# A change to a kernel

A Trainium2 kernel in Tile for eight cores. Each change is traced through the code before it is run; then its result is given, and at the end why.

## The inputs

From the reference program:

~~~python
D_MODEL = 1024
BATCH = 1
SEQ = 256
DEPTH = 1
HEAD_DIM = 64
MOBA_HEADS = D_MODEL // 128
MOBA_WIDTH = MOBA_HEADS * HEAD_DIM
DIFF_HEADS = D_MODEL // 256
DIFF_QK_WIDTH = DIFF_HEADS * 2 * HEAD_DIM
DIFF_VDIM = 2 * HEAD_DIM
DIFF_WIDTH = DIFF_HEADS * DIFF_VDIM
MIX_WIDTH = MOBA_WIDTH + DIFF_WIDTH
IN_WIDTH = 4 * MOBA_WIDTH + 2 * DIFF_QK_WIDTH + 2 * DIFF_WIDTH
MOBA_BLOCK = 256
MOBA_TOPK = 3
MOBA_QCHUNK = 32
DIFF_QBLOCK = 128
NORM_EPS = 1e-6
NEG_INF = -1e30
kernel_name = "hymba_moba_diffattn_alibi_block"
_drawn_inputs = setup_float32
def setup_float32(seed: int = 0) -> dict:
    key = jax.random.key(0)
    ks = jax.random.split(key, 13)
    f32 = jnp.float32
    nrm = lambda k, shape: jax.random.normal(k, shape, dtype=f32)
    return {
        "x": nrm(ks[0], (BATCH, SEQ, D_MODEL)),
        "norm_g": 1.0 + 0.02 * nrm(ks[1], (DEPTH, D_MODEL)),
        "w_in": nrm(ks[2], (DEPTH, D_MODEL, IN_WIDTH)) * D_MODEL ** -0.5,
        "moba_q_norm": 1.0 + 0.02 * nrm(ks[3], (DEPTH, HEAD_DIM)),
        "moba_k_norm": 1.0 + 0.02 * nrm(ks[4], (DEPTH, HEAD_DIM)),
        "diff_q_norm": 1.0 + 0.02 * nrm(ks[5], (DEPTH, HEAD_DIM)),
        "diff_k_norm": 1.0 + 0.02 * nrm(ks[6], (DEPTH, HEAD_DIM)),
        "lambda_q1": 0.1 * nrm(ks[7], (DEPTH, HEAD_DIM)),
        "lambda_k1": 0.1 * nrm(ks[8], (DEPTH, HEAD_DIM)),
        "lambda_q2": 0.1 * nrm(ks[9], (DEPTH, HEAD_DIM)),
        "lambda_k2": 0.1 * nrm(ks[10], (DEPTH, HEAD_DIM)),
        "diff_subln": 1.0 + 0.02 * nrm(ks[11], (DEPTH, DIFF_VDIM)),
        "w_out": nrm(ks[12], (DEPTH, MIX_WIDTH, D_MODEL)) * MIX_WIDTH ** -0.5,
    }
def setup_float32(seed=0):
    import zlib
    import numpy as np
    out = dict(_drawn_inputs(seed))
    spreads = {}
    factors = {'norm_g': 4.009,
     'moba_q_norm': 8.0,
     'moba_k_norm': 8.0,
     'diff_q_norm': 8.0,
     'diff_k_norm': 8.0,
     'lambda_q1': 25.992,
     'lambda_k1': 40.624,
     'lambda_q2': 21.78,
     'lambda_k2': 32.977,
     'diff_subln': 24.467}
    for name, (base, spread) in spreads.items():
        noise = np.random.default_rng([zlib.crc32(name.encode()), seed]).standard_normal(out[name].shape)
        drawn = base * np.exp(spread * noise) if base else spread * noise
        out[name] = __import__('jax').numpy.asarray(drawn.astype(out[name].dtype))
    for name, factor in factors.items():
        out[name] = (out[name] * factor).astype(out[name].dtype)
    return out
def setup_inputs():
    return {k: jnp.asarray(v).astype(jnp.bfloat16) for k, v in setup_float32(0).items()}
~~~

## The kernel

This version passes the check below.

~~~python
import ml_dtypes
import numpy as np
import concourse.bass as bass
from concourse import mybir
BF = mybir.dt.bfloat16
F16 = mybir.dt.float16
F32 = mybir.dt.float32
F32R = mybir.dt.float32r
ALU = mybir.AluOpType
ACT = mybir.ActivationFunctionType
AX = mybir.AxisListType
ET = mybir.EngineType
GROUPS = [list(range(8))]
EPS = 1e-6
LAMBDA_INIT = 0.2
NEG = -1e30
WS = 16.0
def input_shard_spec():
    return {
        "w_in": (None, None, "core_a"),
        "w_out": (None, None, ("core_a", "core_b", "hbm")),
    }
def _core_table():
    rows = np.zeros((8, 128, 8), np.float32)
    for i in range(8):
        f, j = divmod(i, 4)
        if f == 0:
            s0, s1 = 2.0 ** -(2 * j + 1), 2.0 ** -(2 * j + 2)
        else:
            s0 = s1 = 2.0 ** (-2.0 * (j + 1))
        rows[i, :, 0] = f
        rows[i, :, 1] = 1 - f
        rows[i, :, 2] = s0
        rows[i, :, 3] = s1
        rows[i, :, 4] = f / 128.0
        rows[i, :, 5] = f * EPS + (1 - f)
        rows[i, :, 6] = (1 - f) * (1.0 + LAMBDA_INIT)
    return rows
def _ones_table():
    return np.repeat(np.repeat(_core_table()[:, :1, 4:5], 128, 1), 128, 2).astype(ml_dtypes.bfloat16)
def kernel(tc, ins, outs):
    nc = tc.nc
    table = nc.inline_tensor(_core_table(), name="core_table")
    ones_t = nc.inline_tensor(_ones_table(), name="ones_table")
    with (
        tc.sbuf_pool(name="sb", bufs=1) as sb,
        tc.psum_pool(name="ps", bufs=1) as ps,
        tc.manual_schedule(engines={ET.PE, ET.Activation, ET.DVE, ET.SP, ET.Pool}),
    ):
        _body(tc, nc, ins, outs, table, ones_t, sb, ps)
def _body(tc, nc, ins, outs, table, ones_t, sb, ps):
    x, w_in, w_out, out = ins["x"], ins["w_in"], ins["w_out"], outs[0]
    V, S, P, T = nc.vector, nc.scalar, nc.gpsimd, nc.tensor
    S.preload_act_table_set("natural_log_exp_and_others")
    x_sb = sb.tile([128, 2, 1024], BF, name="x_sb")
    for t in range(2):
        nc.sync.dma_start(out=x_sb[:, t, :], in_=x[0, t * 128:(t + 1) * 128, :])
    g8 = sb.tile([128, 8], BF, name="g8")
    nc.sync.dma_start(out=g8[:], in_=ins["norm_g"][0].rearrange("(p c) -> p c", c=8))
    lamv = sb.tile([128, 4, 64], BF, name="lamv")
    pid_a = S.partition_id()
    j_a = S.snap(pid_a % 4)
    pid_s = nc.sync.partition_id()
    j_s = nc.sync.snap(pid_s % 4)
    wv = w_in[0].rearrange("(p c) (s j e) -> p c s j e", c=8, s=4, j=4)
    wqk = sb.tile([128, 2, 8, 128], BF, name="wqk")
    wvg = sb.tile([128, 2, 8, 128], BF, name="wvg")
    def load_w(eng, j, s, dst, a=0, b=8):
        eng.dma_start(out=dst[:, a:b, :], in_=wv[:, a:b, s, bass.ds(j, 1), :].rearrange("p c o e -> p c (o e)"))
    for a in (0, 4):
        load_w(S, j_a, 1, wqk[:, 1, :, :], a, a + 4)
    for a in (0, 4):
        load_w(nc.sync, j_s, 0, wqk[:, 0, :, :], a, a + 4)
    ct = sb.tile([128, 8], F32, name="ct")
    nc.sync.dma_start(out=ct[:], in_=table[bass.ds(pid_s, 1), :, :].rearrange("o p k -> (o p) k"))
    for r, nm_ in enumerate(("lambda_q1", "lambda_k1", "lambda_q2", "lambda_k2")):
        nc.sync.dma_start(out=lamv[:, r, :], in_=ins[nm_][:, :].to_broadcast([128, 64]))
    for sl, d in ((3, 1), (2, 0)):
        for a in (0, 4):
            load_w(nc.sync, j_s, sl, wvg[:, d, :, :], a, a + 4)
    wo = sb.tile([128, 8, 128], BF, name="wo")
    ones = sb.tile([128, 128], BF, name="ones")
    nc.sync.dma_start(out=ones[:], in_=ones_t[bass.ds(pid_s, 1), :, :].rearrange("o p k -> (o p) k"))
    for a, b in ((0, 3), (3, 6), (6, 8)):
        nc.sync.dma_start(out=wo[:, a:b, :], in_=w_out[0, a * 128:b * 128, :].rearrange("(r p) e -> p r e", p=128))
    zero = sb.tile([128, 128], BF, name="zero")
    V.memset(zero[:], 0.0)
    rows = sb.tile([128, 128], BF, name="rows")
    V.memset(rows[:], 0.0)
    zwide = sb.tile([128, 512], BF, name="zwide")
    P.memset(zwide[:], 0.0)
    blk = sb.tile([128, 128], BF, name="blk")
    V.memset(blk[:], 0.0)
    V.memset(blk[0:64, 0:64], 1.0)
    V.memset(blk[64:128, 64:128], 1.0)
    one1 = sb.tile([128, 128], BF, name="one1")
    V.memset(one1[:], 1.0)
    pid_v = V.partition_id()
    o32 = sb.tile([128, 128], BF, name="o32")
    V.memset(o32[:], 1.0 / 32.0)
    ident = sb.tile([128, 128], F16, name="ident")
    P.memset(ident[:], 1.0)
    P.affine_select(out=ident[:], in_=ident[:], pattern=[[-1, 128]], compare_op=ALU.is_equal, fill=0.0, base=0, channel_multiplier=1)
    identb = sb.tile([128, 128], BF, name="identb")
    V.tensor_copy(identb[:], ident[:])
    for r, nm_ in enumerate(("moba_q_norm", "moba_k_norm", "diff_q_norm", "diff_k_norm")):
        P.dma_start(out=rows[r:r + 1, :].rearrange("o (h d) -> o h d", h=2), in_=ins[nm_][:, :].unsqueeze(1).to_broadcast([1, 2, 64]))
    P.dma_start(out=rows[4:5, :], in_=ins["diff_subln"][:, :])
    dist = sb.tile([128, 256], BF, name="dist")
    P.iota(dist[:], pattern=[[1, 256]], base=-128, channel_multiplier=-1, allow_small_or_imprecise_dtypes=True)
    P.affine_select(out=dist[:, 128:256], in_=dist[:, 128:256], pattern=[[-1, 128]], compare_op=ALU.is_ge, fill=NEG, base=0, channel_multiplier=1)
    slope = sb.tile([128, 2, 128], F16, name="slope")
    lj = sb.tile([128, 2, 64], F32, name="lj")
    ld = sb.tile([128, 2], F32, name="ld")
    le = sb.tile([128, 2], F32, name="le")
    lv = lamv[:].rearrange("p (h o) d -> p h o d", o=2)
    warm_ps = ps.tile([128, 128], F32, name="warm_ps", tag="E")
    def warm(n):
        for _ in range(n):
            T.matmul(warm_ps[:], zero[:], zero[:], start=True, stop=True)
    warm(22)
    sp = sb.tile([128, 2, 2], F32, name="sp")
    ms = sb.tile([128, 2], F32, name="ms")
    junk = sb.tile([128, 2, 1024], BF, name="junk")
    rstd = sb.tile([128, 2], F32, name="rstd")
    epsd = sb.tile([128, 2, 128], BF, name="epsd")
    xT = sb.tile([128, 8, 256], BF, name="xT")
    xg = sb.tile([128, 8, 256], BF, name="xg")
    xa_ps = [ps.tile([128, 4, 128], BF, name=f"xa_ps{t}", tag=f"A{t}") for t in range(2)]
    xb_ps = [ps.tile([128, 4, 128], BF, name=f"xb_ps{t}", tag=f"B{t}") for t in range(2)]
    g8f = sb.tile([128, 8], F32, name="g8f")
    g8w = sb.tile([128, 8], F32, name="g8w")
    wqkg = sb.tile([128, 2, 8, 128], F16, name="wqkg")
    TS = (slice(0, 128), slice(128, 256))
    CUT = (512, 560)
    def sumsq_act(t):
        S.activation(junk[:, t, 0:CUT[t]], x_sb[:, t, 0:CUT[t]], ACT.Square, scale=1.0 / 32.0, accum_out=sp[:, t, 0:1])
    def sumsq_dve(t):
        V.scalar_tensor_tensor(out=junk[:, t, CUT[t]:1024], in0=x_sb[:, t, CUT[t]:1024], scalar=1.0 / 1024.0, in1=x_sb[:, t, CUT[t]:1024],
                               op0=ALU.mult, op1=ALU.mult, accum_out=sp[:, t, 1:2])
    def x_transpose(t):
        xv = x_sb[:, t, :].rearrange("p (d c) -> p c d", c=8)
        for c in range(8):
            T.transpose((xa_ps if c < 4 else xb_ps)[t][:, c % 4, :], xv[:, c, :], identb[:])
    def w_act(s, c):
        S.activation(wqkg[:, s, c, :], wqk[:, s, c, :], ACT.Copy, scale=g8w[:, c:c + 1])
    def w_dve(s, c):
        V.tensor_scalar(out=wqkg[:, s, c, :], in0=wqk[:, s, c, :], scalar1=g8w[:, c:c + 1], scalar2=None, op0=ALU.mult)
    def w_pool(s, c):
        P.tensor_scalar(out=wqkg[:, s, c, :], in0=wqk[:, s, c, :], scalar1=g8w[:, c:c + 1], scalar2=1.0, op0=ALU.mult, op1=ALU.mult)
    def xg_act(c):
        S.activation(xg[:, c, :], xT[:, c, :], ACT.Copy, scale=g8f[:, c:c + 1])
    def xg_dve(c):
        V.tensor_scalar(out=xg[:, c, :], in0=xT[:, c, :], scalar1=g8f[:, c:c + 1], scalar2=None, op0=ALU.mult)
    def xg_pool(c):
        P.tensor_scalar(out=xg[:, c, :], in0=xT[:, c, :], scalar1=g8f[:, c:c + 1], scalar2=1.0, op0=ALU.mult, op1=ALU.mult)
    x_transpose(0)
    x_transpose(1)
    sumsq_act(0)
    sumsq_dve(0)
    V.tensor_scalar(out=g8w[:], in0=g8[:], scalar1=WS, scalar2=None, op0=ALU.mult)
    V.tensor_copy(g8f[:], g8[:])
    S.copy(xT[:, 0:4, TS[0]], xa_ps[0][:])
    V.tensor_copy(xT[:, 4:8, TS[0]], xb_ps[0][:])
    sumsq_act(1)
    sumsq_dve(1)
    S.copy(xT[:, 0:4, TS[1]], xa_ps[1][:])
    V.tensor_copy(xT[:, 4:8, TS[1]], xb_ps[1][:])
    w_pool(1, 0)
    w_pool(1, 1)
    w_dve(1, 2)
    w_dve(1, 3)
    w_pool(1, 4)
    w_act(1, 7)
    xg_act(0)
    w_dve(1, 5)
    V.scalar_tensor_tensor(out=ms[:], in0=sp[:, :, 0], scalar=EPS, in1=sp[:, :, 1], op0=ALU.add, op1=ALU.add)
    w_dve(1, 6)
    xg_pool(2)
    w_pool(0, 0)
    w_act(0, 1)
    for t in range(2):
        V.tensor_scalar(out=epsd[:, t, :], in0=identb[:], scalar1=ms[:, t:t + 1], scalar2=64.0 * EPS * WS * WS, op0=ALU.mult, op1=ALU.mult)
    w_dve(0, 2)
    w_dve(0, 3)
    small_ps = ps.tile([128, 5], F32, name="small_ps", tag="A1")
    k_ps = ps.tile([128, 256], F32, name="k_ps", tag="C")
    q_ps = [ps.tile([128, 128], F32, name=f"q_ps{t}", tag=f"B{t}") for t in range(2)]
    ssk_ps = ps.tile([128, 256], F32, name="ssk_ps", tag="A0")
    ssq_ps = [ps.tile([128, 128], F32, name=f"ssq_ps{t}", tag="DW"[t]) for t in range(2)]
    ssk, ssq = ssk_ps[:], (ssq_ps[0][:], ssq_ps[1][:])
    KORDER = (0, 1, 2, 3, 4, 7, 5, 6)
    QORDER = (2, 3, 1, 0, 6, 5, 7, 4)
    def proj_q(t, a, b):
        for c in QORDER[a:b]:
            T.matmul(q_ps[t][:], wqkg[:, 0, c, :], xT[:, c, TS[t]], start=(c == QORDER[0]), stop=(c == QORDER[-1]))
    def add_eps(dst, src):
        T.matmul(dst, one1[:], src, start=True, stop=False)
    s_ps = [[None, None], [None, None]]
    p_sb = [sb.tile([128, 2, 128 * (t + 1)], F16, name=f"p_sb{t}") for t in range(2)]
    def score_bias(t, c):
        s_ps[t][c] = ps.tile([128, 128 * (t + 1)], F32, name=f"s_ps{t}{c}", tag=("A1", "D", "W", "A0")[2 * t + c])
        T.matmul(s_ps[t][c][:], slope[:, c, :], dist[:, 128 - t * 128:256], start=True, stop=False)
    def score(t, c):
        kn = 128 * (t + 1)
        T.matmul(s_ps[t][c][:], qT[c * 64:(c + 1) * 64, TS[t]], kT[c * 64:(c + 1) * 64, 0:kn], start=False, stop=True)
    XORDER = (2, 0, 1, 7, 3, 4, 6, 5)
    def proj_v(t, a=0, b=8):
        for c in XORDER[a:b]:
            T.matmul(v_ps[t][:], xg[:, c, TS[t]], wvg[:, 0, c, :], start=(c == XORDER[0]), stop=(c == XORDER[-1]))
    cols = sb.tile([128, 5], F32, name="cols")
    gains = sb.tile([128, 4], F32, name="gains")
    gqk = sb.tile([128, 1], F32, name="gqk")
    hgain = sb.tile([128, 1], F32, name="hgain")
    sq = sb.tile([128, 2, 256], BF, name="sq")
    rs = sb.tile([128, 2, 256], F32, name="rs")
    kT = sb.tile([128, 256], F16, name="kT")
    qT = sb.tile([128, 256], F16, name="qT")
    nlam = sb.tile([128, 1], F32, name="nlam")
    inv = sb.tile([128, 1], F32, name="inv")
    al = sb.tile([128, 2], F32, name="al")
    oeps = sb.tile([128, 1], F32, name="oeps")
    identa = sb.tile([128, 2, 128], F16, name="identa")
    for c in KORDER:
        T.matmul(k_ps[:], wqkg[:, 1, c, :], xT[:, c, :], start=(c == KORDER[0]), stop=(c == KORDER[-1]))
    S.activation(sq[:, 1, :], k_ps[:], ACT.Square)
    add_eps(ssk, epsd[:])
    for t in range(2):
        add_eps(ssq[t], epsd[:, t, :])
    proj_q(0, 0, 4)
    proj_q(1, 0, 4)
    T.matmul(ssk, blk[:], sq[:, 1, :], start=False, stop=True)
    w_pool(0, 4)
    w_act(0, 5)
    S.activation(rstd[:], ms[:], ACT.Ln)
    S.activation(rstd[:], rstd[:], ACT.Exp, scale=-0.5)
    w_dve(0, 6)
    w_dve(0, 7)
    proj_q(0, 4, 8)
    T.matmul(small_ps[:, 0:5], rows[:], ident[:, 0:5], start=True, stop=True)
    proj_q(1, 4, 8)
    xr = sb.tile([128, 2, 128], BF, name="xr")
    xg_dve(1)
    V.scalar_tensor_tensor(out=lj[:], in0=lv[:, :, 0, :], scalar=ct[:, 0:1], in1=lv[:, :, 1, :], op0=ALU.mult, op1=ALU.mult)
    V.reduce_sum(ld[:], lj[:], axis=AX.X)
    V.tensor_copy(cols[:], small_ps[:, 0:5])
    xg_dve(7)
    V.scalar_tensor_tensor(out=gains[:, 0:1], in0=cols[:, 0:1], scalar=ct[:, 1:2], in1=cols[:, 1:2], op0=ALU.mult, op1=ALU.mult)
    V.scalar_tensor_tensor(out=gains[:, 1:2], in0=cols[:, 2:3], scalar=ct[:, 0:1], in1=cols[:, 3:4], op0=ALU.mult, op1=ALU.mult)
    for c in range(2):
        P.tensor_scalar(out=slope[:, c, :], in0=ident[:], scalar1=ct[:, 2 + c:3 + c], scalar2=1.0, op0=ALU.mult, op1=ALU.mult)
    rd = sb.tile([128, 2, 128], F16, name="rd")
    rb_ps = ps.tile([128, 256], F32, name="rb_ps", tag="E")
    rb = sb.tile([128, 256], F32, name="rb")
    for t in range(2):
        P.tensor_scalar(out=rd[:, t, :], in0=identb[:], scalar1=rstd[:, t:t + 1], scalar2=32.0, op0=ALU.mult, op1=ALU.mult)
    for c in (3, 4, 6):
        xg_pool(c)
    def ln_q(t):
        T.matmul(ssq[t], blk[:], sq[:, 0, TS[t]], start=False, stop=True)
        S.activation(rs[:, 0, TS[t]], ssq[t], ACT.Ln)
    def exp_q(t):
        S.activation(rs[:, 0, TS[t]], rs[:, 0, TS[t]], ACT.Exp, scale=-0.5)
    S.activation(rs[:, 1, :], ssk, ACT.Ln, scale=1.0 / 64.0)
    S.activation(sq[:, 0, TS[0]], q_ps[0][:], ACT.Square)
    S.activation(le[:], ld[:], ACT.Exp)
    S.activation(sq[:, 0, TS[1]], q_ps[1][:], ACT.Square)
    V.tensor_tensor(out=gqk[:], in0=gains[:, 0:1], in1=gains[:, 1:2], op=ALU.add)
    V.tensor_scalar(out=nlam[:], in0=le[:, 1:2], scalar1=le[:, 0:1], scalar2=-LAMBDA_INIT, op0=ALU.subtract, op1=ALU.add)
    V.tensor_scalar(out=inv[:], in0=nlam[:], scalar1=-1.0, scalar2=1.0, op0=ALU.mult, op1=ALU.max)
    S.activation(rs[:, 1, :], rs[:, 1, :], ACT.Exp, scale=-0.5)
    ln_q(0)
    ln_q(1)
    for t in range(2):
        exp_q(t)
    score_bias(0, 0)
    score_bias(1, 1)
    score_bias(0, 1)
    score_bias(1, 0)
    T.matmul(rb_ps[:], o32[:], rd[:], start=True, stop=True)
    V.scalar_tensor_tensor(out=kT[:], in0=k_ps[:], scalar=gqk[:, 0:1], in1=rs[:, 1, :], op0=ALU.mult, op1=ALU.mult)
    V.tensor_tensor(out=inv[:], in0=inv[:], in1=nlam[:], op=ALU.max)
    V.tensor_tensor(out=qT[:, TS[0]], in0=q_ps[0][:], in1=rs[:, 0, TS[0]], op=ALU.mult)
    V.tensor_tensor(out=qT[:, TS[1]], in0=q_ps[1][:], in1=rs[:, 0, TS[1]], op=ALU.mult)
    V.reciprocal(al[:, 0:1], inv[:])
    S.copy(rb[:], rb_ps[:])
    xg_act(5)
    v_ps = [ps.tile([128, 128], F32, name=f"v_ps{t}", tag=("E", "B1")[t]) for t in range(2)]
    for t, c in ((0, 0), (0, 1), (1, 0), (1, 1)):
        score(t, c)
    vs = sb.tile([128, 2, 258], BF, name="vs")
    vs_own = vs[:].rearrange("p t (h x) -> p t h x", x=129)[:, :, :, 0:128:2]
    vs_other = vs[:, :, 1:255].rearrange("p t (h x) -> p t h x", x=127)[:, :, :, 0:127:2]
    def v_own(t):
        src = v_ps[t][:].rearrange("p (h e) -> p h e", h=2)
        if t == 0:
            S.activation(vs_own[:, t], src, ACT.Copy, scale=rstd[:, t:t + 1])
        else:
            V.tensor_scalar(out=vs_own[:, t], in0=src, scalar1=rstd[:, t:t + 1], scalar2=None, op0=ALU.mult)
    def v_other(t):
        P.tensor_scalar(out=vs_other[:, t], in0=vs_own[:, t], scalar1=ct[:, 0:1], scalar2=1.0, op0=ALU.mult, op1=ALU.mult)
    nm = sb.tile([128, 2, 2], F32, name="nm")
    rsum = sb.tile([128, 2, 2], F32, name="rsum")
    dg = sb.tile([128, 2, 2, 128], F16, name="dg")
    def row_max(t, c):
        V.tensor_reduce(out=nm[:, t, c:c + 1], in_=s_ps[t][c][:], axis=AX.X, op=ALU.max, negate=True)
    def exp(t, c):
        S.activation(p_sb[t][:, c, :], s_ps[t][c][:], ACT.Exp, bias=nm[:, t, c:c + 1], accum_out=rsum[:, t, c:c + 1])
    def recip(t, c):
        V.reciprocal(rsum[:, t, c:c + 1], rsum[:, t, c:c + 1])
    def diagonal(t, c):
        if t == 0:
            P.tensor_scalar(out=dg[:, t, c, :], in0=identa[:, c, :], scalar1=rsum[:, t, c:c + 1], scalar2=1.0, op0=ALU.mult, op1=ALU.mult)
        else:
            V.tensor_scalar(out=dg[:, t, c, :], in0=identa[:, c, :], scalar1=rsum[:, t, c:c + 1], scalar2=None, op0=ALU.mult)
    pT0_ps = ps.tile([128, 2, 128], F32, name="pT0_ps", tag="B0")
    pT1_ps = [ps.tile([128, 2, 128], F32, name=f"pT1_ps{c}", tag=("D", "A1")[c]) for c in range(2)]
    pT = [sb.tile([128, 2, t + 1, 128], F16, name=f"pT{t}") for t in range(2)]
    def p_transpose(t, c):
        for kb in range(t + 1):
            dst = pT0_ps[:, c, :] if t == 0 else pT1_ps[c][:, kb, :]
            T.matmul(dst, p_sb[t][:, c, kb * 128:(kb + 1) * 128], dg[:, t, c, :], start=True, stop=True)
    g_ps = ps.tile([128, 256], F32, name="g_ps", tag="C")
    gn = sb.tile([128, 256], F32, name="gn")
    gm = sb.tile([128, 256], F32, name="gm")
    gs = sb.tile([128, 256], F32, name="gs")
    gh = sb.tile([128, 256], F32, name="gh")
    def proj_g(t):
        for c in range(8):
            T.matmul(g_ps[:, TS[t]], wvg[:, 1, c, :], xg[:, c, TS[t]], start=(c == 0), stop=(c == 7))
    row_max(0, 0)
    exp(0, 0)
    V.scalar_tensor_tensor(out=al[:, 1:2], in0=nlam[:], scalar=al[:, 0:1], in1=ct[:, 6:7], op0=ALU.mult, op1=ALU.add)
    for c in range(2):
        P.tensor_scalar(out=identa[:, c, :], in0=ident[:], scalar1=al[:, c:c + 1], scalar2=1.0, op0=ALU.mult, op1=ALU.mult)
    row_max(0, 1)
    exp(0, 1)
    row_max(1, 0)
    exp(1, 0)
    recip(0, 0)
    row_max(1, 1)
    exp(1, 1)
    recip(0, 1)
    proj_g(0)
    proj_g(1)
    P.tensor_scalar(out=gains[:, 2:3], in0=cols[:, 4:5], scalar1=ct[:, 0:1], scalar2=(1.0 - LAMBDA_INIT), op0=ALU.mult, op1=ALU.mult)
    P.tensor_tensor(out=oeps[:], in0=al[:, 0:1], in1=al[:, 0:1], op=ALU.mult)
    P.tensor_tensor(out=hgain[:], in0=gains[:, 2:3], in1=ct[:, 1:2], op=ALU.add)
    P.tensor_tensor(out=oeps[:], in0=oeps[:], in1=ct[:, 5:6], op=ALU.mult)
    diagonal(0, 0)
    diagonal(0, 1)
    V.tensor_tensor(out=gn[:], in0=g_ps[:], in1=rb[:], op=ALU.mult)
    recip(1, 0)
    V.tensor_scalar(out=gm[:], in0=gn[:], scalar1=-40.0, scalar2=None, op0=ALU.max)
    recip(1, 1)
    diagonal(1, 0)
    proj_v(0)
    v_own(0)
    v_other(0)
    S.activation(gm[:], gm[:], ACT.Exp, scale=-1.0)
    proj_v(1)
    p_transpose(0, 0)
    p_transpose(0, 1)
    S.copy(pT[0][:, :, 0, :], pT0_ps[:])
    diagonal(1, 1)
    v_own(1)
    v_other(1)
    P.tensor_scalar(out=gh[:], in0=gn[:], scalar1=hgain[:, 0:1], scalar2=1.0, op0=ALU.mult, op1=ALU.mult)
    p_transpose(1, 0)
    p_transpose(1, 1)
    S.activation(gm[:], gm[:], ACT.Ln, bias=1.0)
    V.tensor_copy(pT[1][:, 0, :, :], pT1_ps[0][:])
    V.tensor_copy(pT[1][:, 1, :, :], pT1_ps[1][:])
    V.tensor_copy(xr[:], x_sb[:, :, bass.ds(pid_v * 128, 128)])
    HALVES = (slice(0, 64), slice(64, 128))
    PIECES = [(t, r) for t in range(2) for r in HALVES]
    every = [sb.tile([128, 8, 64], BF, name=f"every{i}") for i in range(4)]
    yall = [sb.tile([128, 8, 128], BF, name=f"yall{t}") for t in range(2)]
    got = {}
    osq = sb.tile([128, 2, 128], BF, name="osq")
    og = sb.tile([128, 2, 128], F32, name="og")
    ors = sb.tile([128, 2, 128], F32, name="ors")
    mixT = [sb.tile([128, 64], BF, name=f"mixT{i}") for i in range(4)]
    y = [sb.tile([128, 128], BF, name=f"y{i}") for i in range(4)]
    oa_ps = [ps.tile([128, 128], F32, name=f"oa_ps{t}", tag=("A0", "B0")[t]) for t in range(2)]
    ov_ps = [ps.tile([128, 128], F32, name=f"ov_ps{t}", tag=("W", "E")[t]) for t in range(2)]
    os_ps = [ps.tile([128, 128], F32, name=f"os_ps{t}", tag=("C", "B1")[t]) for t in range(2)]
    y_ps = [ps.tile([128, 128], F32, name=f"y_ps{i}", tag=("D", "A1", "A0", "C")[i]) for i in range(4)]
    def values(t):
        n = 2 * (t + 1)
        for dst in (oa_ps[t], ov_ps[t]):
            for i in range(n):
                c, kb = i // (t + 1), i % (t + 1)
                T.matmul(dst[:], vs[:, kb, c:256:2], pT[t][:, c, kb, :], start=(i == 0), stop=(i == n - 1))
        S.activation(osq[:, t, :], oa_ps[t][:], ACT.Square)
    def sub_ln(t):
        S.activation(ors[:, t, :], os_ps[t][:], ACT.Ln, bias=oeps[:, 0:1])
    def sub_exp(t):
        S.activation(ors[:, t, :], ors[:, t, :], ACT.Exp, scale=-0.5)
    def gated(t):
        V.tensor_tensor(out=og[:, t, :], in0=ov_ps[t][:], in1=gs[:, TS[t]], op=ALU.mult)
    def mix(t):
        for i in (2 * t, 2 * t + 1):
            r = PIECES[i][1]
            V.tensor_tensor(out=mixT[i][:], in0=og[:, t, r], in1=ors[:, t, r], op=ALU.mult)
            got[i] = cc.remote_dma_broadcast_einops(every[i][:], mixT[i][:], remote_sem=cc.sems[i], repeat="R p f -> S p R f")
    with tc.collective(replica_groups=GROUPS, shared_outs=[b[:] for b in every + yall], sems=8) as cc:
        values(0)
        S.activation(gm[:], gm[:], ACT.Exp, scale=-1.0)
        for t in range(2):
            V.tensor_tensor(out=gs[:, TS[t]], in0=gh[:, TS[t]], in1=gm[:, TS[t]], op=ALU.mult)
        T.matmul(os_ps[0][:], ones[:], osq[:, 0, :], start=True, stop=True)
        sub_ln(0)
        values(1)
        sub_exp(0)
        T.matmul(os_ps[1][:], ones[:], osq[:, 1, :], start=True, stop=True)
        gated(0)
        mix(0)
        gated(1)
        sub_ln(1)
        sub_exp(1)
        mix(1)
        for i, (t, r) in enumerate(PIECES):
            T.matmul(y_ps[i][r, :], ident[:, r], xr[:, t, :], start=True, stop=False)
        warm_ps = ps.tile([128, 512], F32, name="warm2_ps", tag="B0")
        for _ in range(4):
            T.matmul(warm_ps[:], zero[:], zwide[:], start=True, stop=True)
        for i, (t, r) in enumerate(PIECES):
            cc.wait_inc(cc.sems[i], got[i], acquire=[every[i][:]])
            for k in range(8):
                T.matmul(y_ps[i][r, :], every[i][:, k, :], wo[:, k, :], start=False, stop=(k == 7))
            S.copy(y[i][r, :], y_ps[i][r, :])
            got[4 + i] = cc.remote_dma_broadcast_einops(yall[t][r], y[i][r, :], remote_sem=cc.sems[4 + i], repeat="R p f -> S p R f")
        for i, (t, r) in enumerate(PIECES):
            cc.wait_inc(cc.sems[4 + i], got[4 + i], acquire=[yall[t][r]])
    for t in range(2):
        for r in (slice(0, 48), slice(48, 128)):
            nc.sync.dma_start(out=out[0, t * 128 + r.start:t * 128 + r.stop, :], in_=yall[t][r].rearrange("p r e -> p (r e)"))
~~~

## The check

Each version is built for the chip and then run in the instruction-level simulator with its race detector on. The run must end, and the outputs must be finite and agree with the reference within bounds. A version can fail by a data race, a semaphore race, a deadlock, NaN or inf, wrong values, a read of memory that it has not written, or a refusal by the build. The simulator fills memory that was never written with NaN and refuses most reads of bytes that still belong to an earlier tile. Tile gives a tile its slot at its first write; tiles of one tag take their slots in the order in which the code first writes them, while other ready work may be reordered; a deadlock over slots is found when the kernel is built.

## Change 1, to the kernel above

~~~diff
--- before.py
+++ after.py
@@ -21,7 +21,7 @@
         "w_out": (None, None, ("core_a", "core_b", "hbm")),
     }
 def _core_table():
-    rows = np.zeros((8, 128, 8), np.float32)
+    rows = np.zeros((8, 128, 9), np.float32)
     for i in range(8):
         f, j = divmod(i, 4)
         if f == 0:
@@ -35,6 +35,8 @@
         rows[i, :, 4] = f / 128.0
         rows[i, :, 5] = f * EPS + (1 - f)
         rows[i, :, 6] = (1 - f) * (1.0 + LAMBDA_INIT)
+        rows[i, 0:4, 7] = (1 - f, f, 0, 0)
+        rows[i, 0:4, 8] = (0, 0, f * (1.0 - LAMBDA_INIT), 1 - f)
     return rows
 def _ones_table():
     return np.repeat(np.repeat(_core_table()[:, :1, 4:5], 128, 1), 128, 2).astype(ml_dtypes.bfloat16)
@@ -71,7 +73,7 @@
         load_w(S, j_a, 1, wqk[:, 1, :, :], a, a + 4)
     for a in (0, 4):
         load_w(nc.sync, j_s, 0, wqk[:, 0, :, :], a, a + 4)
-    ct = sb.tile([128, 8], F32, name="ct")
+    ct = sb.tile([128, 9], F32, name="ct")
     nc.sync.dma_start(out=ct[:], in_=table[bass.ds(pid_s, 1), :, :].rearrange("o p k -> (o p) k"))
     for r, nm_ in enumerate(("lambda_q1", "lambda_k1", "lambda_q2", "lambda_k2")):
         nc.sync.dma_start(out=lamv[:, r, :], in_=ins[nm_][:, :].to_broadcast([128, 64]))
@@ -85,8 +87,9 @@
         nc.sync.dma_start(out=wo[:, a:b, :], in_=w_out[0, a * 128:b * 128, :].rearrange("(r p) e -> p r e", p=128))
     zero = sb.tile([128, 128], BF, name="zero")
     V.memset(zero[:], 0.0)
-    rows = sb.tile([128, 128], BF, name="rows")
-    V.memset(rows[:], 0.0)
+    rows = sb.tile([4, 2, 128], BF, name="rows")
+    V.memset(rows[:], 1.0)
+    rprod = sb.tile([4, 128], F32, name="rprod")
     zwide = sb.tile([128, 512], BF, name="zwide")
     P.memset(zwide[:], 0.0)
     blk = sb.tile([128, 128], BF, name="blk")
@@ -103,9 +106,9 @@
     P.affine_select(out=ident[:], in_=ident[:], pattern=[[-1, 128]], compare_op=ALU.is_equal, fill=0.0, base=0, channel_multiplier=1)
     identb = sb.tile([128, 128], BF, name="identb")
     V.tensor_copy(identb[:], ident[:])
-    for r, nm_ in enumerate(("moba_q_norm", "moba_k_norm", "diff_q_norm", "diff_k_norm")):
-        P.dma_start(out=rows[r:r + 1, :].rearrange("o (h d) -> o h d", h=2), in_=ins[nm_][:, :].unsqueeze(1).to_broadcast([1, 2, 64]))
-    P.dma_start(out=rows[4:5, :], in_=ins["diff_subln"][:, :])
+    for r, k, nm_ in ((0, 0, "moba_q_norm"), (0, 1, "moba_k_norm"), (1, 0, "diff_q_norm"), (1, 1, "diff_k_norm")):
+        P.dma_start(out=rows[r:r + 1, k, :].rearrange("o (h d) -> o h d", h=2), in_=ins[nm_][:, :].unsqueeze(1).to_broadcast([1, 2, 64]))
+    P.dma_start(out=rows[2:3, 0, :], in_=ins["diff_subln"][:, :])
     dist = sb.tile([128, 256], BF, name="dist")
     P.iota(dist[:], pattern=[[1, 256]], base=-128, channel_multiplier=-1, allow_small_or_imprecise_dtypes=True)
     P.affine_select(out=dist[:, 128:256], in_=dist[:, 128:256], pattern=[[-1, 128]], compare_op=ALU.is_ge, fill=NEG, base=0, channel_multiplier=1)
@@ -183,7 +186,7 @@
         V.tensor_scalar(out=epsd[:, t, :], in0=identb[:], scalar1=ms[:, t:t + 1], scalar2=64.0 * EPS * WS * WS, op0=ALU.mult, op1=ALU.mult)
     w_dve(0, 2)
     w_dve(0, 3)
-    small_ps = ps.tile([128, 5], F32, name="small_ps", tag="A1")
+    small_ps = ps.tile([128, 2], F32, name="small_ps", tag="A1")
     k_ps = ps.tile([128, 256], F32, name="k_ps", tag="C")
     q_ps = [ps.tile([128, 128], F32, name=f"q_ps{t}", tag=f"B{t}") for t in range(2)]
     ssk_ps = ps.tile([128, 256], F32, name="ssk_ps", tag="A0")
@@ -208,10 +211,7 @@
     def proj_v(t, a=0, b=8):
         for c in XORDER[a:b]:
             T.matmul(v_ps[t][:], xg[:, c, TS[t]], wvg[:, 0, c, :], start=(c == XORDER[0]), stop=(c == XORDER[-1]))
-    cols = sb.tile([128, 5], F32, name="cols")
-    gains = sb.tile([128, 4], F32, name="gains")
-    gqk = sb.tile([128, 1], F32, name="gqk")
-    hgain = sb.tile([128, 1], F32, name="hgain")
+    cols = sb.tile([128, 2], F32, name="cols")
     sq = sb.tile([128, 2, 256], BF, name="sq")
     rs = sb.tile([128, 2, 256], F32, name="rs")
     kT = sb.tile([128, 256], F16, name="kT")
@@ -237,16 +237,15 @@
     w_dve(0, 6)
     w_dve(0, 7)
     proj_q(0, 4, 8)
-    T.matmul(small_ps[:, 0:5], rows[:], ident[:, 0:5], start=True, stop=True)
+    V.tensor_tensor(out=rprod[:], in0=rows[:, 0, :], in1=rows[:, 1, :], op=ALU.mult)
     proj_q(1, 4, 8)
+    T.matmul(small_ps[:], rprod[:], ct[0:4, 7:9], start=True, stop=True)
     xr = sb.tile([128, 2, 128], BF, name="xr")
-    xg_dve(1)
     V.scalar_tensor_tensor(out=lj[:], in0=lv[:, :, 0, :], scalar=ct[:, 0:1], in1=lv[:, :, 1, :], op0=ALU.mult, op1=ALU.mult)
     V.reduce_sum(ld[:], lj[:], axis=AX.X)
-    V.tensor_copy(cols[:], small_ps[:, 0:5])
+    xg_dve(1)
+    V.tensor_copy(cols[:], small_ps[:])
     xg_dve(7)
-    V.scalar_tensor_tensor(out=gains[:, 0:1], in0=cols[:, 0:1], scalar=ct[:, 1:2], in1=cols[:, 1:2], op0=ALU.mult, op1=ALU.mult)
-    V.scalar_tensor_tensor(out=gains[:, 1:2], in0=cols[:, 2:3], scalar=ct[:, 0:1], in1=cols[:, 3:4], op0=ALU.mult, op1=ALU.mult)
     for c in range(2):
         P.tensor_scalar(out=slope[:, c, :], in0=ident[:], scalar1=ct[:, 2 + c:3 + c], scalar2=1.0, op0=ALU.mult, op1=ALU.mult)
     rd = sb.tile([128, 2, 128], F16, name="rd")
@@ -265,9 +264,9 @@
     S.activation(sq[:, 0, TS[0]], q_ps[0][:], ACT.Square)
     S.activation(le[:], ld[:], ACT.Exp)
     S.activation(sq[:, 0, TS[1]], q_ps[1][:], ACT.Square)
-    V.tensor_tensor(out=gqk[:], in0=gains[:, 0:1], in1=gains[:, 1:2], op=ALU.add)
     V.tensor_scalar(out=nlam[:], in0=le[:, 1:2], scalar1=le[:, 0:1], scalar2=-LAMBDA_INIT, op0=ALU.subtract, op1=ALU.add)
     V.tensor_scalar(out=inv[:], in0=nlam[:], scalar1=-1.0, scalar2=1.0, op0=ALU.mult, op1=ALU.max)
+    V.tensor_tensor(out=inv[:], in0=inv[:], in1=nlam[:], op=ALU.max)
     S.activation(rs[:, 1, :], rs[:, 1, :], ACT.Exp, scale=-0.5)
     ln_q(0)
     ln_q(1)
@@ -278,11 +277,11 @@
     score_bias(0, 1)
     score_bias(1, 0)
     T.matmul(rb_ps[:], o32[:], rd[:], start=True, stop=True)
-    V.scalar_tensor_tensor(out=kT[:], in0=k_ps[:], scalar=gqk[:, 0:1], in1=rs[:, 1, :], op0=ALU.mult, op1=ALU.mult)
-    V.tensor_tensor(out=inv[:], in0=inv[:], in1=nlam[:], op=ALU.max)
+    V.scalar_tensor_tensor(out=kT[:], in0=k_ps[:], scalar=cols[:, 0:1], in1=rs[:, 1, :], op0=ALU.mult, op1=ALU.mult)
+    V.reciprocal(al[:, 0:1], inv[:])
     V.tensor_tensor(out=qT[:, TS[0]], in0=q_ps[0][:], in1=rs[:, 0, TS[0]], op=ALU.mult)
     V.tensor_tensor(out=qT[:, TS[1]], in0=q_ps[1][:], in1=rs[:, 0, TS[1]], op=ALU.mult)
-    V.reciprocal(al[:, 0:1], inv[:])
+    V.scalar_tensor_tensor(out=al[:, 1:2], in0=nlam[:], scalar=al[:, 0:1], in1=ct[:, 6:7], op0=ALU.mult, op1=ALU.add)
     S.copy(rb[:], rb_ps[:])
     xg_act(5)
     v_ps = [ps.tile([128, 128], F32, name=f"v_ps{t}", tag=("E", "B1")[t]) for t in range(2)]
@@ -330,7 +329,6 @@
             T.matmul(g_ps[:, TS[t]], wvg[:, 1, c, :], xg[:, c, TS[t]], start=(c == 0), stop=(c == 7))
     row_max(0, 0)
     exp(0, 0)
-    V.scalar_tensor_tensor(out=al[:, 1:2], in0=nlam[:], scalar=al[:, 0:1], in1=ct[:, 6:7], op0=ALU.mult, op1=ALU.add)
     for c in range(2):
         P.tensor_scalar(out=identa[:, c, :], in0=ident[:], scalar1=al[:, c:c + 1], scalar2=1.0, op0=ALU.mult, op1=ALU.mult)
     row_max(0, 1)
@@ -343,9 +341,7 @@
     recip(0, 1)
     proj_g(0)
     proj_g(1)
-    P.tensor_scalar(out=gains[:, 2:3], in0=cols[:, 4:5], scalar1=ct[:, 0:1], scalar2=(1.0 - LAMBDA_INIT), op0=ALU.mult, op1=ALU.mult)
     P.tensor_tensor(out=oeps[:], in0=al[:, 0:1], in1=al[:, 0:1], op=ALU.mult)
-    P.tensor_tensor(out=hgain[:], in0=gains[:, 2:3], in1=ct[:, 1:2], op=ALU.add)
     P.tensor_tensor(out=oeps[:], in0=oeps[:], in1=ct[:, 5:6], op=ALU.mult)
     diagonal(0, 0)
     diagonal(0, 1)
@@ -365,7 +361,7 @@
     diagonal(1, 1)
     v_own(1)
     v_other(1)
-    P.tensor_scalar(out=gh[:], in0=gn[:], scalar1=hgain[:, 0:1], scalar2=1.0, op0=ALU.mult, op1=ALU.mult)
+    P.tensor_scalar(out=gh[:], in0=gn[:], scalar1=cols[:, 1:2], scalar2=1.0, op0=ALU.mult, op1=ALU.mult)
     p_transpose(1, 0)
     p_transpose(1, 1)
     S.activation(gm[:], gm[:], ACT.Ln, bias=1.0)
~~~

### Trace

1. Hunks in order.
- `_core_table`: width 8 becomes 9; columns 7 and 8 are set on rows 0 to 3.
- `ct`: [128, 9] F32.
- `rows`: [4, 2, 128] BF, memset to 1.0; `rprod` [4, 128] F32 is new.
- Gain DMAs: five, to `rows[r, k]`.
- `small_ps`: [128, 2], tag A1.
- `cols`: [128, 2]; `gains`, `gqk`, `hgain` go.
- A product on DVE; the small matmul moves after `proj_q(1, 4, 8)`, with F32 operands; `xg_dve(1)` moves; two gain instructions go.
- The `gqk` add goes; the `inv` max moves up.
- `kT` takes `cols[:, 0:1]`; the reciprocal and the `al[:, 1:2]` line move up.
- Two Pool gain instructions go; `gh` takes `cols[:, 1:2]`.

2. Table. Core i has `f, j = divmod(i, 4)`. For core 0, f = 0: column 7 on partitions 0..3 is (1, 0, 0, 0), column 8 is (0, 0, 0, 1). For core 5, f = 1: (0, 1, 0, 0) and (0, 0, 0.8, 0). `np.zeros` fills the other partitions. Columns 0 to 6 keep their indices, so `_ones_table` still takes f/128 from `4:5`. Source and destination of the `ct` DMA are both 128 by 9. Every element of `ct` is written.

3. Does any partition of `rows` stay unwritten or keep a wrong value? `V.memset(rows[:], 1.0)` covers all 4 x 2 x 128. The DMAs then write (0,0), (0,1), (1,0), (1,1) and (2,0). Left at 1.0 are (2,1), (3,0) and (3,1). Each norm destination is 1 x 2 x 64, as is its broadcast source; the subln source is 1 x 128, as is `rows[2:3, 0, :]`. The memset precedes the DMAs in the code on overlapping bytes, so Tile records the write-after-write dependency and makes the Pool queue wait. No byte is missing.

4. The product `rprod = rows[:, 0, :] * rows[:, 1, :]`. Both inputs are SBUF on partitions 0 to 3, in one quadrant, so the Trainium skill's VectorE hang condition about two inputs starting in different quadrants does not arise. The output is F32 SBUF. Row 0 is moba q*k, row 1 diff q*k, row 2 subln*1, row 3 is 1. It reads the five DMA results and Tile adds the waits.

5. Is `T.matmul(small_ps[:], rprod[:], ct[0:4, 7:9])` legal and shaped right? The stationary operand is K = 4 by M = 128, the moving one K = 4 by N = 2, the output [128, 2] F32 in PSUM. Both inputs are F32, so no mixture with a 16-bit type occurs. Both start on partition 0. The moving start is 7*4 = 28 bytes into `ct`, a multiple of 4. An fp32 matmul loads its own weights; the code issues no separate load. The contraction reads only partitions 0 to 3, all written by steps 2 and 4. It is a single group, start and stop both true, alone in its A1 bank.

6. Do the numbers equal the old ones? For f = 0, column 0 of the result is row 0, moba q*k; the old `gqk` was q*(1-f)*k plus diff q*f*k, the same. Column 1 is row 3, 1.0; the old `hgain` was subln*f*0.8 + (1-f) = 1. For core 5, column 0 is row 1 and column 1 is 0.8*subln; the old values match. The other products are finite numbers times 0. The product stays in F32, so no bf16 rounding is added before `kT`. The two heads repeat the 64 gains in both halves, as before.

7. Can PE and DVE wait on each other? PE issues proj_q(0, 4, 8), proj_q(1, 4, 8), then the small matmul. Those projections need `w_dve(0, 6)` and `w_dve(0, 7)`, both before the new product on DVE. The product needs only the DMAs and memset. Then DVE runs lj, `reduce_sum`, `xg_dve(1)` and the `cols` copy; the copy waits for the small matmul, which waits for the already issued product. `xg_dve(1)` needs `g8f` and `xT`, written early on DVE and ACT. No edge points back.

8. Tag A1: `xa_ps[1]`, `small_ps`, `s_ps[0][0]`, `pT1_ps[1]`, `y_ps[1]`. The last reader of the first is `S.copy(xT[:, 0:4, TS[1]], ...)`, long before. `small_ps` is read by the `cols` copy, which precedes DVE's later work; `score_bias(0, 0)` on PE then needs that release. Between them DVE needs nothing from score_bias. First-write order remains the same, and the bank is not shared in time.

9. Moved scalar chain. DVE order is now nlam, `inv` = max(-nlam, 1), `inv` = max(inv, nlam), kT, reciprocal into `al[:, 0:1]`, the two qT lines, then `al[:, 1:2]`. `nlam` needs `le`, whose ACT Exp comes from `ld`, written before. `inv` is at least 1, so the reciprocal is finite. The Trainium skill says a same-engine read-after-write on VectorE can read a stale scalar without a semaphore; here `nlam` is the scalar's source and Tile tracks these tiles' dependencies and emits the waits, the `al` pair also having two qT instructions between. Values equal the old ones.

10. Later readers. `identa` on Pool reads `al[:, 0:2]`, now both written earlier than before. `oeps` reads `al[:, 0:1]` and `ct[:, 5:6]`; its two instructions remain adjacent on Pool over the same partitions, under Tile's dependency. `gh` reads `cols[:, 1:2]`, SBUF F32, legal for Pool, which does not touch PSUM here. `kT` reads `cols[:, 0:1]`, written by the copy well ahead; `k_ps` is its only PSUM tensor input.

11. Stale names: `gains`, `gqk` and `hgain` have no printed reader left. `cols[:, 2]` to `cols[:, 4]` likewise. Removing the two gain lines on DVE and two on Pool drops only waits on their own inputs. SBUF changes are small: `rprod` adds 512 bytes and `rows` grows by 256 per partition.

12. Forecast. No fault survives on any schedule traced. The riskiest new access is the F32 matmul over `rprod[:]` and `ct[0:4, 7:9]`, closed by matching 4-partition F32 operands, the full memset to 1.0 and the table's rows 0 to 3. What remains is an unseen builder rule on F32 matmul operands; the version is expected to pass.

Verdict before the run: it passes the check (chance of passing: 90 in 100).

### Result

The version passed the check.

## Why change 1 passed

A near version read memory that it had not written, or went out of bounds:

~~~text
concourse.bass_interp.WorkerFailure: Worker process crashed during simulation: 1 (exit code 1), 2 (exit code 1), 3 (exit code 1), 4 (exit code 1), 5 (exit code 1), 6 (exit code 1), 7 (exit code 1), 8 (exit code 1)
Worker 1 raised RuntimeError: Attempt to read data for sbuf tensor rprod_139 (id: 16) accessed memory that's uninitialized
(The other workers' errors are in this exception's `raised`, and on stderr.)
~~~

From that version to this one:

~~~diff
--- before.py
+++ after.py
@@ -238,8 +238,8 @@
     w_dve(0, 7)
     proj_q(0, 4, 8)
+    V.tensor_tensor(out=rprod[:], in0=rows[:, 0, :], in1=rows[:, 1, :], op=ALU.mult)
     proj_q(1, 4, 8)
     T.matmul(small_ps[:], rprod[:], ct[0:4, 7:9], start=True, stop=True)
     xr = sb.tile([128, 2, 128], BF, name="xr")
-    V.tensor_tensor(out=rprod[:], in0=rows[:, 0, :], in1=rows[:, 1, :], op=ALU.mult)
     V.scalar_tensor_tensor(out=lj[:], in0=lv[:, :, 0, :], scalar=ct[:, 0:1], in1=lv[:, :, 1, :], op0=ALU.mult, op1=ALU.mult)
     V.reduce_sum(ld[:], lj[:], axis=AX.X)
~~~

The place where this change could most easily break is `rprod`, a new buffer with one writer on DVE and one reader on PE. The reader is `T.matmul(small_ps[:], rprod[:], ct[0:4, 7:9], start=True, stop=True)`. The line that keeps it right is `V.tensor_tensor(out=rprod[:], in0=rows[:, 0, :], in1=rows[:, 1, :], op=ALU.mult)`, written before that matmul, so Tile sees a write followed by a read and puts a wait on PE.

The near version has the same product after the matmul in the code. Tile derives its dependencies from the order in which the code makes the accesses, so there the matmul depends on no writer, and the product only comes behind it. The message shows it: "Attempt to read data for sbuf tensor rprod_139 (id: 16) accessed memory that's uninitialized". The message does not name the reading instruction; the small matmul is the only reader of `rprod` in the code.

The product's own inputs are whole: `V.memset(rows[:], 1.0)` fills all of [4, 2, 128] before the five gain DMAs, so the slots without a gain hold 1.0. The rule comes from the code and the message; how it would run on a chip is not run.

The trace in hindsight. The forecast was right. Steps 3, 4 and 7 decided it: the memset covers `rows`, the product reads it, and step 7 has the matmul wait "for the already issued product". The result settles the doubt left in step 12, "an unseen builder rule on F32 matmul operands": the build took those operands. The figure in step 11, "`rows` grows by 256 per partition", recounts as right: the old tile was 128 bf16, 256 bytes, and the new one is 2 x 128 bf16, 512 bytes. Step 10 is false where it says that the two `oeps` instructions "remain adjacent on Pool": in the old code the `hgain` add stood between them, and they became adjacent only when the change removed it. The slip is harmless, because Tile orders the second after the first by their dependency on `oeps`, as the step also says.

Step 12 named the riskiest access but credited the operand shapes and the memset; the order of product and matmul, in step 7, is what the near version lacks.

To carry over. When a change adds a buffer between two engines under Tile, check that the line that writes it stands before the line that reads it in the code, since a read traced first gets no wait on the later write.
